# A change to a kernel

A Trainium2 kernel in raw Bass. Each change is traced through the code before it is run; then its result is given, and at the end why.

## The inputs

From the reference program:

~~~python
D_MODEL = 1024
BATCH = 1
SEQ = 256
DEPTH = 2
N_A_LAYERS = DEPTH // 2
N_B_LAYERS = DEPTH - N_A_LAYERS
PLE_DIM = 256
DN_ALPHA = (2.0 * DEPTH) ** 0.25
DN_BETA = (8.0 * DEPTH) ** -0.25
NORM_EPS = 1e-5
ML_HEADS = 8
ML_QK_DIM = D_MODEL // (2 * ML_HEADS)
ML_V_DIM = D_MODEL // ML_HEADS
ML_CHUNK = 64
ML_Q_END = ML_HEADS * ML_QK_DIM
ML_K_END = 2 * ML_HEADS * ML_QK_DIM
ML_V_END = ML_K_END + ML_HEADS * ML_V_DIM
ML_I_END = ML_V_END + ML_HEADS
ML_F_END = ML_I_END + ML_HEADS
ML_IN_COLS = ML_F_END + D_MODEL
MLA_HEADS = 8
MLA_NOPE_DIM = 128
MLA_ROPE_DIM = 64
MLA_V_DIM = 128
MLA_KV_RANK = 256
MLA_Q_RANK = 384
ROPE_THETA = 10000.0
ATTN_BLOCK = 128
PEER_HEADS = 8
PEER_N_KEYS = 128
PEER_N_EXPERTS = PEER_N_KEYS * PEER_N_KEYS
PEER_KEY_DIM = 256
PEER_HALF = PEER_KEY_DIM // 2
PEER_TOPK = 16
PEER_BLOCK = 128
DEPTH_2 = 1
RET_HEADS = 4
RET_QK_DIM = 128
RET_V_DIM = 256
RET_CHUNK = 128
RET_QK_W = RET_HEADS * RET_QK_DIM
RET_V_W = RET_HEADS * RET_V_DIM
def setup_inputs(seed=0):
    out = dict(first_inputs(seed))
    for name, value in second_inputs(seed + 1).items():
        if name != "x":
            out[name + "_2"] = value
    return out
def setup_inputs(seed=0):
    import zlib
    import numpy as np
    out = dict(_drawn_inputs(seed))
    spreads = {}
    factors = {'kv_norm_g': 4.924, 'b_q_norm_g': 6.532, 'na_rel_bias_2': 8.0, 'ffn2_post_norm_2': 3.654}
    for name, (base, spread) in spreads.items():
        noise = np.random.default_rng([zlib.crc32(name.encode()), seed]).standard_normal(out[name].shape)
        drawn = base * np.exp(spread * noise) if base else spread * noise
        out[name] = __import__('jax').numpy.asarray(drawn.astype(out[name].dtype))
    for name, factor in factors.items():
        out[name] = (out[name] * factor).astype(out[name].dtype)
    return out
~~~

## The kernel

This version passes the check below. Parts that the changes do not touch are left out, as marked.

~~~python
from contextlib import ExitStack
import numpy as np
import concourse.bass as bass
from concourse import mybir
P = 128
D = 1024
T = 256
TB = T // P
KC = D // P
RING = 4
BODY = 8
F32 = mybir.dt.float32
# ... lines 13 to 18 left out
AX = mybir.AxisListType.X
ds = bass.ds
LAYERS = 2
DN_ALPHA = (2.0 * LAYERS) ** 0.25
NORM_EPS = 1e-5
RMS_EPS = 1e-6
# ... lines 25 to 32 left out
GATE_ROWS = [slice(0, H8), slice(32, 32 + H8)]
# ... lines 34 to 45 left out
RET_H = 4
# ... lines 47 to 51 left out
STREAM = (
# ... lines 53 to 56 left out
    + [("ffn1_in", 2 * FF_TILES), ("ffn1_out", FF_TILES)]
    + [("rqk", 8), ("rv", 8), ("rg", 8), ("nqk", 8), ("nv", 4), ("g_ret", 8), ("g_na", 8)]
    + [("na_out", 4), ("ret_out", 8), ("mix_out", 8)]
    + [("ffn2_in", 2 * FF_TILES), ("ffn2_out", FF_TILES)]
)
ACC_ORDER = ["a_v", "a_og", "a_out", "v0", "ple_gate0", "kv_q_down", "uq_rope", "up_v", "b_out",
             "v1", "ple_gate1", "ffn1_out", "rqk", "rv", "rg", "nv", "g_ret", "g_na",
             "na_out", "ret_out", "mix_out", "ffn2_out"]
TURN_ORDER = ["ml_out", "ln0_0", "ln0_1", "ln1_0", "ln1_1", "x2", "rqk", "ret"]
LN_TURNS = ["ln0_0", "ln0_1", "ln1_0", "ln1_1"]
SUM_TURNS = ["x1", "merged"]
DIAG_TURNS = LN_TURNS + ["rms1", "rms2", "rms3"]
PAIRED = {"a_out", "v0", "ple_gate0", "v1", "ple_gate1", "ffn1_out", "ret_out", "mix_out", "ffn2_out"}
def starts(items):
    out, at = {}, 0
    for name, n in items:
        out[name] = at
        at += n
# ... lines 75 to 108 left out
SLOT_ORDER = (
# ... lines 110 to 115 left out
    + turn("rms1") + [("ffn1", 2 * FF_TILES)] + turn("rms2") + [("nqk", 8)] + turn("rqk")
# ... lines 117 to 120 left out
SPLIT_STAGES = {"a_qk", "a_v", "a_og", "a_out", "b_out", "wq0", "u0", "v0", "ple_gate0", "kv_q_down", "wq1", "u1", "v1", "ple_gate1", "ffn1_in", "ffn1_out",
                "rqk", "rv", "rg", "nqk", "nv", "g_ret", "g_na", "na_out", "ret_out", "mix_out", "ffn2_in", "ffn2_out"}
# ... lines 123 to 125 left out
TURNED_STAGES = ("a_out", "wq0", "ple_gate0", "kv_q_down", "wq1", "ple_gate1", "ffn1_in", "rqk", "ret_out", "mix_out",
# ... lines 127 to 147 left out
def program(nc, a, out):
    with ExitStack() as ctx:
        def sbuf(name, shape, dt=F32):
            return ctx.enter_context(nc.sbuf_tensor(name, shape, dt))
        def sem(name):
            return ctx.enter_context(nc.semaphore(name))
        ps = ctx.enter_context(nc.psum_tensor("ps", [P, 8, 512], F32))
        ring = sbuf("ring", [P, RING, D])
        big_at = nc.sbuf_base
        big = sbuf("big", [P, EXPERT_TILES * T])
        X = sbuf("X", [P, TB, D])
        w_hi = sbuf("w_hi", [P, 2, D], F32R)
        w_lo = sbuf("w_lo", [P, 2, D], F32R)
        x_parts = sbuf("x_parts", [P, 2, KC, T], F32R)
        x_hi, x_lo = x_parts[:, 0], x_parts[:, 1]
        SC = sbuf("SC", [P, 4096])
        tops = sbuf("tops", [P, 1024])
        ident = sbuf("ident", [P, P])
        iota = sbuf("iota", [P, P])
        zeros = sbuf("zeros", [P, 512], BF16)
        cols = sbuf("cols", [P, 37])
        col = sbuf("col", [P, 6, 16])
# ... lines 170 to 176 stand in the diff
            names = "abcd"[:len(shape)]
            return v.rearrange(f"p ({' '.join(names)}) -> p {' '.join(names)}",
                               **{k: s for k, s in zip(names, shape)})
        def buf(at, *shape):
# ... lines 181 to 183 left out
        def acc_rows(tb):
            return ps[:, 2 * tb:2 * tb + 2, :].rearrange("p a b -> p (a b)")
        def bank(s):
            return ps[:, 4 + s % 4, :]
        rows = SC[:, 2 * 1024:4 * 1024].rearrange("p (r n) -> p r n", r=2)
# ... lines 189 to 207 left out
        halves = [SC[:, 2304 + k * T:2304 + (k + 1) * T].bitcast(U32) for k in range(2)]
# ... lines 209 to 213 left out
            return big[:, at:at + T] if isinstance(turns, int) else big[:, ds(at, T)]
        tiles_hi = sem("tiles_hi")
        tiles_low = [sem("tiles_low_dve"), sem("tiles_low_pool")]
        seconds_here = sem("seconds_here")
        gates_activated = sem("gates_activated")
        gelus_done = sem("gelus_done")
        diag_ready = sem("diag_ready")
        mean_ready = sem("mean_ready")
        inverse_ready = sem("inverse_ready")
        sigmoids_here = sem("sigmoids_here")
        products_here = sem("products_here")
        first_summed = sem("first_summed")
        first_centred = sem("first_centred")
# ... lines 227 to 239 left out
        acc_full = sem("acc_full")
        acc_moved = sem("acc_moved")
        turn_ready = sem("turn_ready")
        act_step = sem("act_step")
        dve_step = sem("dve_step")
        pool_step = sem("pool_step")
        sqrt_wanted = sem("sqrt_wanted")
        sqrt_done = sem("sqrt_done")
# ... lines 248 to 253 left out
        x_rows = sem("x_rows")
# ... lines 255 to 259 left out
        eps_set = sem("eps_set")
# ... lines 261 to 302 left out
        def used(name):
            return slice(0, LATENTS if name == "kv_q_down" else D)
# ... lines 305 to 330 left out
        def acc_here(eng, name, tb=TB - 1):
            eng.wait_ge(acc_full, TB * ACC[name] + tb + 1)
        def acc_gone(eng, name):
            eng.wait_ge(acc_moved, TB * ACC[name] + TB)
        def acc_free(pe, name, tb):
            if ACC[name]:
                pe.wait_ge(acc_moved, TB * (ACC[name] - 1) + tb + 1)
        def head_rows(h):
            return slice(64 * (h % 2), 64 * (h % 2) + 64)
# ... lines 340 to 345 left out
            def wait(self):
                self.eng.wait_ge(self.sem, self.n)
# ... lines 348 to 351 left out
        ml_sig = buf(3 * BK, TB, D)
        ml_raw = buf(4 * BK, TB, H8, 129)
        ml_hn = buf(6 * BK, TB, D)
# ... lines 355 to 362 left out
        ple_sig = buf(3 * BK, TB, D)
        ple_side = buf(4 * BK, TB, D)
# ... lines 365 to 368 left out
        mla_v = buf(3 * BK, TB, D)
# ... lines 370 to 384 left out
        sq_junk = buf(10 * BK, D)
# ... lines 386 to 392 left out
        post_tmp = buf(7 * BK, TB, D)
        rqk = buf(0, TB, 2 * RET_H, 2, 64)
        rqk_rot = buf(BK, TB, 2 * RET_H, 2, 64)
        rqkT = buf(2 * BK, 2 * RET_H, T)
        ret_v = buf(3 * BK, TB, D)
        ret_g = buf(4 * BK, TB, D)
# ... lines 399 to 405 left out
        sig_ret = buf(9 * BK, TB, D)
        sig_na = buf(10 * BK, TB, D)
# ... lines 408 to 418 left out
        merged = buf(0, TB, D)
        merged_tmp = buf(BK, TB, D)
# ... lines 421 to 426 left out
        def _(sp):
            def load(name, w, j):
                i = TILE[name] + j
                if i >= RING:
                    before = TILE_NAMES[i - RING]
                    if before in SPLIT_STAGES:
                        low_here(sp, SPLIT[before] + i - RING - TILE[before])
                    else:
                        sp.wait_ge(tiles_begun, i - RING + 2)
                sp.dma_start(tile(i)[:, 0:w.shape[2]], w[j]).then_inc(tile_landed[i % RING], 16)
            def stream(name, w):
                n, j = w.shape[0], 0
                if n >= 3 * BODY:
# ... lines 440 to 442 left out
                    with sp.Fori(1, looped // BODY, 1) as turns:
                        for j in range(BODY):
                            i = TILE[name] + j
                            low_here(sp, SPLIT[name] + BODY + j - RING, turns - 1)
                            sp.dma_start(tile(i), w[ds(turns * BODY + j, 1), :, :].rearrange("a p n -> p (a n)")
                                         ).then_inc(tile_landed[i % RING], 16)
                    j = looped
                for j in range(j, n):
                    load(name, w, j)
            for name, _ in STREAM:
                stream(name, a[name])
# ... lines 454 to 460 stand in the diff
        def _(pool):
            step = Steps(pool, pool_step)
            nc.gpsimd.memset(zeros[:], 0.0).then_inc(zeros_set, 1)
# ... lines 464 to 469 stand in the diff
                if wait:
                    pool.wait_ge(*wait)
                for r in range(ROW_SETS[k]):
                    pool.dma_start(rows[:, r, :], a[f"rows{k}"][r:r + 1, :].to_broadcast([P, D])).then_inc(rows_in, 16)
# ... lines 474 to 488 left out
            def scale_first(name):
                n = LN_TURNS.index(name)
                pool.wait_ge(rows_in, 16 * sum(ROW_SETS[:n + 1]))
                for f in range(2):
                    at = slice(512 * f, 512 * f + 512)
                    pool.wait_ge(first_centred, 2 * n + f + 1)
                    nc.gpsimd.tensor_tensor(X[:, 0, at], X[:, 0, at], rows[:, 0, at], ALU.mult
                                            ).then_inc(first_scaled, 1)
            def sum_first(name, total, addend):
                n = SUM_TURNS.index(name)
                pool.wait_ge(products_here, 3 * n + 1)
                for f in range(2):
                    at = slice(512 * f, 512 * f + 512)
# ... lines 502 to 505 left out
            for layer in range(LAYERS):
# ... lines 507 to 514 left out
                if not layer:
                    sum_first("x1", X, ple_sig)
# ... lines 517 to 522 left out
            for dst, name in ((ret_cos, "ret_cos"), (ret_sin, "ret_sin"), (na_colmask, "na_colmask"),
                              (ret_logit, "ret_logit"), (ret_up, "ret_up"), (ret_down, "ret_down")):
                src = a[name] if name != "ret_logit" else a[name].to_broadcast([P, 2 * RET_H])
                pool.dma_start(dst, src).then_inc(mix_in, 16)
            take_low(pool, "rqk", 0)
# ... lines 528 to 530 left out
            take_low(pool, "mix_out", 0)
# ... lines 532 to 535 left out
        def _(pe):
            def begins_tile(mm):
                mm.then_inc(tiles_begun, 1)
            def to_acc(name, lhs, n, width=D, here=None):
                halves = [(f, min(512, width - 512 * f)) for f in range((width + 511) // 512)]
                for k in range(n):
# ... lines 542 to 545 left out
                    for tb in range(TB):
                        if k == 0:
                            acc_free(pe, name, tb)
                        for f, cnt in halves:
# ... lines 550 to 559 left out
            def x_hi_of(turn, q):
                pe.wait_ge(x_hi_ready, 4 * PART_TURNS.index(turn) + q + 2)
# ... lines 562 to 611 left out
            def split_wide(name, j, xs, k, first, last, turns=0, width=D, per_tile=1, blocks=None):
                halves = [(f, min(512, width - 512 * f)) for f in range((width + 511) // 512)]
# ... lines 614 to 920 left out
            for q in range(3):
                s = SLOT["rope"] + q
                slot_free(pe, s)
                for c in range(2 if q < 2 else 0):
                    for tb in range(TB):
                        src = q_rot[:, tb].rearrange("p a b c -> p (a b c)")[:, (2 * q + c) * P:(2 * q + c + 1) * P]
                        mm = nc.tensor.transpose(bank(s)[:, (2 * c + tb) * P:(2 * c + tb + 1) * P], src, ident[:])
                for tb in range(TB if q == 2 else 0):
                    src = rope_k2[:, tb].rearrange("p a b c -> p (a b c)")
# ... lines 930 to 1000 left out
            split_to_acc("rqk", turn="rms2")
# ... lines 1002 to 1005 left out
            turn_over("rqk", rqk_rot.rearrange("p t h a b -> p t (h a b)"))
# ... lines 1007 to 1073 left out
            split_to_acc("mix_out", turn="merged")
# ... lines 1075 to 1077 left out
        def _(act):
# ... lines 1079 to 1081 left out
            def sqrt_table():
                S.activation(spare[:], ident[:, 0:1], ACT.Sqrt)
            def square_roots(n, at=0):
                sqrts[0] += 1
                act.wait_ge(sqrt_wanted, sqrts[0])
# ... lines 1087 to 1098 stand in the diff
                S.activation(col[:, 1, tb:tb + 1], mv[:, tb, 1:2], ACT.Sqrt, bias=eps[:, 1:2]).then_inc(sqrt_done, 1)
            def block_diag(name, tb):
                act.wait_ge(inverse_ready, TB * LN_TURNS.index(name) + tb + 1)
                S.mul(diag[:, tb], ident[:], col[:, 1, tb:tb + 1]).then_inc(diag_ready, 1)
            def roots_by_block(name, following):
                n = LN_TURNS.index(name)
                block_root(0)
                act.wait_ge(mean_ready, n + 1)
                for f in range(2):
                    at = slice(512 * f, 512 * f + 512)
                    S.activation(X[:, 0, at], X[:, 0, at], ACT.Identity, bias=col[:, 2, 0:1]).then_inc(first_centred, 1)
                block_diag(name, 0)
                take_high(act, following, 0)
# ... lines 1112 to 1137 left out
            def highs(name, first, last, following=None):
                for j in range(first, last):
                    take_high(act, name, j)
                if following:
                    take_high(act, following, 0)
            def split_from_slots(name, dst, n, first=1, following=None):
                for j in range(first, n + 2):
                    if j < n:
                        take_high(act, name, j)
                    elif j == n and following:
                        take_high(act, following, 0)
# ... lines 1149 to 1155 left out
            def highs_and_seconds(name, n, following=None):
                for j in range(1, n + 2):
                    if j < n:
                        take_high(act, name, j)
                    elif j == n and following:
                        take_high(act, following, 0)
# ... lines 1162 to 1168 left out
            def from_acc(name, dst, func, width=D):
                for tb in range(TB):
                    acc_here(act, name, tb)
                    S.activation(dst(tb), acc_rows(tb)[:, 0:width], func).then_inc(acc_moved, 1)
# ... lines 1173 to 1178 left out
            def log_sigmoid_part(dst, src, tmp):
                step(S.activation(tmp, src, ACT.Abs))
                step.wait()
                step(S.activation(tmp, tmp, ACT.Exp, scale=-1.0))
                step.wait()
                return S.activation(dst, tmp, ACT.Ln, bias=1.0)
# ... lines 1185 to 1189 left out
            split_from_slots("a_qk", ml_qk, 8, first=2, following="a_v")
            act.dma_start(X[:], a["x"]).then_inc(x_in, 16)
            highs("a_v", 1, 4)
            act.wait_ge(gates_scanned, 1)
            S.activation(ml_rows[0:H8, 9, :], ml_rows[0:H8, 8, :], ACT.Exp, scale=-1.0).then_inc(floor_ready, 1)
            highs("a_v", 4, 8, following="a_og")
            for tb in range(TB):
                acc_here(act, "a_v", tb)
                S.copy(ml_v[:, tb, :, 0:P], acc_rows(tb).rearrange("p (h n) -> p h n", h=H8)).then_inc(acc_moved, 1)
            act.wait_ge(gate_cols_ready, 1)
            def ml_decay(h):
# ... lines 1201 to 1204 left out
                step(S.activation(ml_w[:, h % 2, 0:T], bank(s)[:, 0:T], ACT.Exp, scale=-1.0,
                                  bias=gate_cols[:, 0, h:h + 1]))
                step.wait()
                ins = S.activation(ml_w[:, h % 2, T:T + P], bank(s)[:, T:T + P], ACT.Exp, scale=-1.0,
                                   bias=gate_cols[:, 1, h:h + 1])
# ... lines 1210 to 1219 left out
                free(S.copy(ml_raw[:, :, h, :], bank(s).rearrange("p (t n) -> p t n", t=TB)[:, :, 0:129]), s)
            from_acc("a_og", lambda tb: ml_sig[:, tb, :], ACT.Sigmoid)
            act.wait_ge(consts_in, 16 * CONST_LOADS)
            sqrt_table()
# ... lines 1224 to 1230 stand in the diff
                highs_and_seconds(f"wq{layer}", 16)
                highs(f"u{layer}", 0, 2)
                for half in range(2):
                    for tb in range(TB):
                        for g in range(2):
                            s = SLOT[f"scores{layer}"] + 4 * half + 2 * tb + g
                            slot_here(act, s)
                            at = tb * 2048 + (8 * half + 4 * g) * P
# ... lines 1239 to 1249 left out
                def experts_with_gates(j):
# ... lines 1251 to 1256 left out
                    if done:
# ... lines 1258 to 1262 left out
                        act.sem_inc(gelu_ready, 1)
                def keep_gates(n):
                    s = group_slot(layer, n)
                    slot_here(act, s)
                    tiles = slice(after(n) + 1, EXPERT_TILES)
# ... lines 1268 to 1329 left out
                for tb in range(TB):
                    acc_here(act, f"ple_gate{layer}", tb)
                    S.activation(acc_rows(tb), acc_rows(tb), ACT.Sigmoid).then_inc(sigmoids_here, 1)
# ... lines 1333 to 1335 left out
            act.wait_ge(first_summed, 2 * SUM_TURNS.index("x1") + 2)
# ... lines 1337 to 1340 left out
            highs("kv_q_down", 1, 6)
            act.wait_ge(angles_ready, 1)
            S.activation(sincos.rearrange("p a b c -> p (a b c)"), angle.rearrange("p a b c -> p (a b c)"),
                         ACT.Sin).then_inc(sines_ready, 1)
# ... lines 1345 to 1351 stand in the diff
                    step.wait()
                    step(S.activation(sq_junk[:, 0:hi - lo], latent[:, tb, lo:hi], ACT.Square, scale=(hi - lo) ** -0.5,
                                      accum_out=col[:, 2, 2 * tb + k:2 * tb + k + 1]))
                step.wait()
                S.activation(col[:, 1, 2 * tb:2 * tb + 2], col[:, 2, 2 * tb:2 * tb + 2], ACT.Sqrt, bias=eps[:, 1:2]
                             ).then_inc(sqrt_done, 1)
# ... lines 1358 to 1366 left out
            for tb in range(TB):
                acc_here(act, "uq_rope", tb)
                ins = S.copy(q_rope[:, tb].rearrange("p a h c -> p h a c"),
                             acc_rows(tb)[:, 0:512].rearrange("p (h a c) -> p h a c", h=H8, a=2))
                ins.then_inc(acc_moved, 1)
# ... lines 1372 to 1381 left out
            def exponents(name, n, h, dst, parts, scale):
                act.wait_ge(maxima_ready, n + h + 1)
                for tb, (lo, hi) in enumerate(parts):
                    src = bank(SLOT[(name, "scores", h)]) if name == "mla" else na_s[:, h % 2]
                    step(S.activation(dst[:, h % 2, lo:hi], src[:, lo:hi], ACT.Exp, scale=scale,
                                      bias=col[:, 2 + h % 2, 8 + tb:9 + tb],
                                      accum_out=col[:, 4 + h % 2, tb:tb + 1]))
                step.wait()
                act.sem_inc(exps_ready, 1)
# ... lines 1391 to 1429 left out
                highs(f"ffn{n}_out", 1, 4)
                sqrt_table()
                highs(f"ffn{n}_out", 4, FF_TILES)
            def pre_norm(ready):
# ... lines 1434 to 1452 stand in the diff
            log_sigmoid_part(ret_lg[:, 1, :], ret_logit, ret_lg[:, 0, :]).then_inc(logits_ready, 1)
            highs("rqk", 4, 8, following="rv")
            from_acc("rqk", lambda tb: rqk[:, tb].rearrange("p h a b -> p (h a b)"), ACT.Copy)
            highs("rv", 1, 8, following="rg")
            from_acc("rv", lambda tb: ret_v[:, tb, :], ACT.Copy)
            highs("rg", 1, 8, following="nqk")
            from_acc("rg", lambda tb: ret_g[:, tb, :], ACT.Silu)
            highs_and_seconds("nqk", 8, following="nv")
            turned("rqk", rqkT)
# ... lines 1462 to 1467 left out
            highs("nv", 3, 4, following="g_ret")
# ... lines 1469 to 1484 left out
            for h in range(RET_H):
# ... lines 1486 to 1496 left out
                for tb in range(TB):
                    step.wait()
                    step(S.activation(ret_junk, bank(s)[:, tb * T:(tb + 1) * T], ACT.Square,
                                      accum_out=col[:, 3, RET_H * tb + h:RET_H * tb + h + 1]))
                step.wait()
                act.sem_inc(slot_moved[s % 4], 1)
            act.sem_inc(sums_ready, 1)
# ... lines 1504 to 1508 left out
            highs("ret_out", 1, 8, following="mix_out")
            turned_parts("merged")
            highs("mix_out", 1, 4)
# ... lines 1512 to 1521 stand in the diff
            counts = {"sqrt": 0, "rows": 0, "sums": 0}
            V = nc.vector
            def tt(out, x, y, op):
# ... lines 1525 to 1530 left out
            def wait():
                step.wait()
            def by_halves(op):
                for f in range(2):
                    for tb in range(TB):
                        op(tb, slice(512 * f, 512 * f + 512))
                    wait()
                    dve.sem_inc(turn_ready, 1)
            def inverse_roots(n, wanted=True):
                if wanted:
                    wait()
                    dve.sem_inc(sqrt_wanted, 1)
                counts["sqrt"] += 1
                dve.wait_ge(sqrt_done, counts["sqrt"])
                step(V.reciprocal(col[:, 1, 0:n], col[:, 1, 0:n]))
# ... lines 1546 to 1562 left out
            def low_parts(name, first, last, gain=None):
                for q in range(first, last):
                    s = SLOT[f"turn_{name}"] + q
                    dve.wait_ge(x_hi_ready, 4 * PART_TURNS.index(name) + q + 2)
                    if gain is None:
                        c = slice(2 * q, 2 * q + 2)
# ... lines 1569 to 1577 left out
            def lows(name, first, last, following=None):
                for j in range(first, last):
                    take_low(dve, name, j)
                if following:
                    take_low(dve, following, 0)
# ... lines 1583 to 1593 left out
            def rows_here():
                counts["rows"] += 1
                dve.wait_ge(rows_in, 16 * sum(ROW_SETS[:counts["rows"]]))
            def acc_moved_up_to(name, tb):
                dve.wait_ge(acc_moved, TB * ACC[name] + tb + 1)
            def reciprocal_root(at):
                counts["sqrt"] += 1
                dve.wait_ge(sqrt_done, counts["sqrt"])
                step(V.reciprocal(col[:, 1, at:at + 1], col[:, 1, at:at + 1]))
                wait()
            def root_of(tb, at):
                reciprocal_root(at)
                V.tensor_scalar(diag[:, tb], ident[:], col[:, 1, at:at + 1], None, ALU.mult).then_inc(diag_ready, 1)
            def inverse_of(at):
                counts["sqrt"] += 1
                dve.wait_ge(sqrt_done, counts["sqrt"])
                V.reciprocal(col[:, 1, at:at + 1], col[:, 1, at:at + 1]).then_inc(inverse_ready, 1)
            def layer_norm(name, turn):
                for tb, total in enumerate((X[:, 0, :], acc_rows(1))):
                    acc_here(dve, name, tb)
                    ins = V.scalar_tensor_tensor(out=total, in0=X[:, tb, :], scalar=DN_ALPHA, in1=acc_rows(tb),
                                                 op0=ALU.mult, op1=ALU.add)
                    if tb == 0:
                        ins.then_inc(acc_moved, 1)
# ... lines 1618 to 1627 left out
                    dve.sem_inc(sqrt_wanted, 1)
                    if tb == 0:
                        V.tensor_scalar(col[:, 2, 0:1], mv[:, 0, 0:1], -1.0, None, ALU.mult).then_inc(mean_ready, 1)
                rows_here()
                for f in range(2):
                    at = slice(512 * f, 512 * f + 512)
                    V.scalar_tensor_tensor(out=X[:, 1, at], in0=total[:, at], scalar=mv[:, 1, 0:1],
                                           in1=rows[:, 0, at], op0=ALU.subtract, op1=ALU.mult).then_inc(turn_ready, 1)
# ... lines 1636 to 1638 left out
                dve.sem_inc(acc_moved, 1)
            def products(name, here, dst, factor):
                n = SUM_TURNS.index(name)
                for tb, parts in enumerate(((0, D), (0, 512, D))):
                    here(tb)
                    for lo, hi in zip(parts, parts[1:]):
                        V.tensor_tensor(dst[:, tb, lo:hi], acc_rows(tb)[:, lo:hi], factor[:, tb, lo:hi], ALU.mult
                                        ).then_inc(products_here, 1)
                    dve.wait_ge(products_here, 3 * n + 1 + 2 * tb)
                    dve.sem_inc(acc_moved, 1)
            def scaled_rows(turn, tb):
                slot_here(dve, SLOT[f"turn_{turn}"] + 3)
                stt(X[:, tb, :], X[:, tb, :], col[:, 1, tb:tb + 1], rows[:, 1, :], ALU.mult, ALU.add)
                wait()
                if tb == TB - 1:
                    dve.sem_inc(rows_used, 1)
# ... lines 1655 to 1659 left out
            def mean_square_roots(n, width, eps, src=2):
                counts["sums"] += 1
                dve.wait_ge(sums_ready, counts["sums"])
                ts(col[:, 0, 0:n], col[:, src, 0:n], 1.0 / width, eps, ALU.mult, ALU.add)
                inverse_roots(n)
# ... lines 1665 to 1684 stand in the diff
            V.tensor_tensor(x_lo[:], XT, x_hi[:], ALU.subtract).then_inc(xt_split, 1)
            lows("a_qk", 0, 2)
            s = SLOT["gates"]
            slot_here(dve, s)
# ... lines 1689 to 1694 left out
            dve.sem_inc(slot_moved[s % 4], 1)
            dve.sem_inc(gates_split, 1)
# ... lines 1697 to 1712 left out
            dve.sem_inc(gates_scanned, 1)
            lows("a_qk", 7, 8)
            lows("a_v", 0, 8, following="a_og")
# ... lines 1716 to 1719 left out
            dve.sem_inc(slot_moved[s % 4], 1)
            dve.sem_inc(gate_cols_ready, 1)
# ... lines 1722 to 1746 left out
            c16 = lambda k: col[:, k, 0:16].rearrange("p (t h) -> p t h", t=TB)
# ... lines 1748 to 1751 left out
            step(V.reciprocal(col[:, 2, :], col[:, 3, :]))
            wait()
            tt(col[:, 3, :], col[:, 2, :], col[:, 2, :], ALU.mult)
            wait()
            tt(col[:, 4, :], col[:, 3, :], mv[:, :, 1], ALU.mult)
            wait()
            ts(col[:, 0, :], col[:, 4, :], NORM_EPS, None, ALU.add)
            inverse_roots(16)
            tt(col[:, 5, :], col[:, 1, :], col[:, 2, :], ALU.mult)
            wait()
            acc_gone(dve, "a_og")
            def gated_heads(tb, features):
                for h in range(features.start // P, features.stop // P):
                    k = H8 * tb + h
                    at = ml_hn[:, tb, h * P:(h + 1) * P]
                    stt(at, at, col[:, 5, k:k + 1], ml_sig[:, tb, h * P:(h + 1) * P], ALU.mult, ALU.mult)
# ... lines 1768 to 1785 left out
            def routing(layer):
# ... lines 1787 to 1802 left out
                top = col[:, 2, 0:16]
# ... lines 1804 to 1806 left out
                step(V.tensor_scalar(halves[0], fi, 4, None, ALU.logical_shift_right))
                step(V.tensor_scalar(halves[1], fi, 15, None, ALU.bitwise_and))
                wait()
                tt(fv, fv, top[:, :, None].to_broadcast([P, 16, TOPK]), ALU.subtract)
                for k in range(2):
                    step(V.tensor_copy(HL[:, k].rearrange("p t h k -> p (t h k)"), halves[k]))
                wait()
                dve.sem_inc(softmax_wanted, 1)
# ... lines 1815 to 1825 left out
            def gates_from_exps(layer):
                fv = FV.rearrange("p t h k -> p (t h) k")
                dve.wait_ge(softmax_exps, layer + 1)
                step(V.tensor_reduce(col[:, 2, 0:16], fv, AX, ALU.add))
                wait()
                step(V.reciprocal(col[:, 3, 0:16], col[:, 2, 0:16]))
# ... lines 1832 to 1834 left out
                dve.sem_inc(routes_ready, 1)
            def peer(layer):
# ... lines 1837 to 1913 left out
                else:
                    for tb in range(TB):
# ... lines 1916 to 1918 left out
                        dve.sem_inc(acc_moved, 1)
                        V.tensor_tensor(X[:, tb, :], X[:, tb, :], ple_sig[:, tb, :], ALU.add).then_inc(turn_ready, 1)
# ... lines 1921 to 1923 left out
            tt(X[:, 1, :], X[:, 1, :], ple_sig[:, 1, :], ALU.add)
# ... lines 1925 to 1949 left out
            dve.sem_inc(angles_ready, 1)
# ... lines 1951 to 1966 left out
            def latents_of(tb):
                acc_here(dve, "kv_q_down", tb)
                V.tensor_copy(latent[:, tb, :], acc_rows(tb)[:, 0:LATENTS]).then_inc(latents_here, 1)
                dve.wait_ge(latents_here, tb + 1)
                dve.sem_inc(acc_moved, 1)
            def latent_roots(tb):
                counts["sqrt"] += 1
                dve.wait_ge(sqrt_done, counts["sqrt"])
                at = slice(2 * tb, 2 * tb + 2)
                step(V.reciprocal(col[:, 1, at], col[:, 1, at]))
                wait()
                for k in (1, 0):
                    step(V.tensor_scalar(latent_diag[:, tb, k], ident[:], col[:, 1, 2 * tb + k:2 * tb + k + 1], None,
                                         ALU.mult))
                wait()
                dve.sem_inc(latents_ready, 1)
# ... lines 1983 to 1999 left out
            dve.sem_inc(rope_ready, 1)
            def maxima(h, src, parts, scale):
                for tb, (lo, hi) in enumerate(parts):
                    step(V.tensor_reduce(col[:, 2 + h % 2, 10 + tb:11 + tb], src[:, lo:hi], AX, ALU.max))
                wait()
                ts(col[:, 2 + h % 2, 8:10], col[:, 2 + h % 2, 10:12], -scale, None, ALU.mult)
                wait()
                dve.sem_inc(maxima_ready, 1)
            def normalise(n, h, p, parts):
                dve.wait_ge(exps_ready, n + h + 1)
                step(V.reciprocal(col[:, 4 + h % 2, 2:4], col[:, 4 + h % 2, 0:2]))
                wait()
                for tb, (lo, hi) in enumerate(parts):
                    ts(p[:, h % 2, lo:hi], p[:, h % 2, lo:hi], col[:, 4 + h % 2, 2 + tb:3 + tb], None, ALU.mult)
                wait()
                dve.sem_inc(probs_ready, 1)
# ... lines 2016 to 2022 left out
            def mla_probs(h):
                normalise(0, h, mla_p, parts)
                dve.sem_inc(slot_moved[SLOT[("mla", "scores", h)] % 4], 1)
# ... lines 2026 to 2040 left out
            def ffn(n):
                base, looped = SLOT[f"ffn{n}"], 2 * FF_TILES // BODY
                def product(j, turns=0):
                    at = slice(j, j + 1) if isinstance(turns, int) else ds(turns * 4 + j, 1)
# ... lines 2045 to 2065 left out
                        pair(j, turns - 1)
                for j in range(4 * looped, FF_TILES):
                    pair(j)
                lows(f"ffn{n}_out", 1, FF_TILES)
# ... lines 2070 to 2076 stand in the diff
            dve.wait_ge(mix_in, 16 * 6)
            dve.wait_ge(logits_ready, 1)
            ts(ret_lg[:, 2, :], ret_logit, 0.0, None, ALU.min)
            dve.wait_ge(na_bias_in, 64)
            for tb in range(TB):
                v = na_bias[:, tb].rearrange("p h r c -> p (h r) c")
                tt(v, v, na_colmask[:, None, :].to_broadcast([P, 32, 64]), ALU.add)
                lows("rqk", 5 + 2 * tb, min(7 + 2 * tb, 8))
# ... lines 2085 to 2087 left out
            acc_gone(dve, "rqk")
            for tb in range(TB):
                bc = lambda v: v[:, None, :].to_broadcast([P, 2 * RET_H, 64])
                rotate(rqk_rot[:, tb, :, 0, :], rqk_rot[:, tb, :, 1, :], rqk[:, tb, :, 0, :], rqk[:, tb, :, 1, :],
# ... lines 2092 to 2095 left out
            dve.sem_inc(turn_ready, 2)
# ... lines 2097 to 2099 left out
            turned("rqk", rqkT)
            lows("nv", 1, 2)
            nparts = ((0, T), (T, 2 * T))
            def na_max(h):
# ... lines 2104 to 2111 left out
                dve.sem_inc(slot_moved[s % 4], 1)
# ... lines 2113 to 2119 left out
            lows("nv", 2, 4, following="g_ret")
# ... lines 2121 to 2129 left out
            def ret_exponent(h):
# ... lines 2131 to 2135 left out
                dve.sem_inc(decay_wanted, 1)
            ret_exponent(0)
            for h in range(RET_H):
# ... lines 2139 to 2148 left out
                dve.sem_inc(slot_moved[s % 4], 1)
# ... lines 2150 to 2156 left out
            mean_square_roots(2 * RET_H, T, RMS_EPS, src=3)
            acc_gone(dve, "rg")
            def gated_retention(tb, features):
                if tb == 0 and features.start:
                    take_low(dve, "na_out", 3)
                for h in range(features.start // T, features.stop // T):
                    k = RET_H * tb + h
                    stt(ret_y[:, tb, h, :], ret_y[:, tb, h, :], col[:, 1, k:k + 1],
# ... lines 2165 to 2167 left out
            acc_here(dve, "na_out", 0)
            V.tensor_tensor(merged[:, 0, :], sig_na[:, 0, :], acc_rows(0), ALU.mult).then_inc(acc_moved, 1)
            low_parts("ret", 0, 1)
            acc_here(dve, "na_out", 1)
            V.tensor_tensor(merged[:, 1, :], sig_na[:, 1, :], acc_rows(1), ALU.mult).then_inc(acc_moved, 1)
            low_parts("ret", 1, 4)
            lows("ret_out", 1, 8)
# ... lines 2175 to 2185 stand in the diff
def wide(w):
    return np.ascontiguousarray(w.reshape(-1, P, w.shape[1]))
def by_feature(v):
# ... lines 2189 to 2216 left out
def layout(i):
    w, wmix = i["a_w_in"][0], i["w_mix_in_2"][0]
    gate_w = np.zeros((D, GATE_WIDTH), w.dtype)
    for g, at in enumerate(GATE_ROWS):
        gate_w[:, at] = w[:, 2048 + g * H8:2048 + (g + 1) * H8]
    kv_up, uq = i["kv_w_up"].reshape(KV_RANK, H8, 2 * P), i["b_w_uq"][0].reshape(Q_RANK, H8, P + ROPE)
    at = np.clip(np.arange(64)[None, :] - np.arange(64)[:, None] + 15, 0, 30)
    m = {
# ... lines 2225 to 2234 left out
        "up_k": wide(kv_up[:, :, 0:P].reshape(KV_RANK, D)), "up_v": wide(kv_up[:, :, P:].reshape(KV_RANK, D)),
        "uq_nope": wide(uq[:, :, 0:P].reshape(Q_RANK, D)), "uq_rope": wide(uq[:, :, P:].reshape(Q_RANK, 512)),
        "b_out": wide(i["b_w_out"][0]),
        "rqk": wide(wmix[:, 0:1024]), "rv": wide(wmix[:, 1024:2048]), "rg": wide(wmix[:, 2048:3072]),
        "nqk": tall(wmix[:, 3072:4096]),
        "nv": np.ascontiguousarray(wmix[:, 4096:4608].reshape(4, 2, P, 512).transpose(0, 2, 1, 3)).reshape(4, P, D),
        "g_ret": wide(wmix[:, 4608:5632]), "g_na": wide(wmix[:, 5632:6656]),
        "ret_out": wide(i["w_ret_out_2"][0]), "na_out": wide(i["w_na_out_2"][0]),
        "mix_out": wide(i["w_mix_out_2"][0]),
# ... lines 2244 to 2246 left out
    for n in (1, 2):
        t = tall(i[f"ffn{n}_w_in_2"][0])
        m[f"ffn{n}_in"] = np.stack([t[:FF_TILES], t[FF_TILES:]], axis=1).reshape(2 * FF_TILES, P, D)
        m[f"ffn{n}_out"] = wide(i[f"ffn{n}_w_out_2"][0])
    for l in range(LAYERS):
        m[f"p{l}"] = by_feature(i["p"][l, 0])
        m[f"wq{l}"] = tall(i["peer_w_q"][l])
        m[f"keys{l}"] = np.ascontiguousarray(
            i["peer_sub_keys"][l].reshape(2, KC, P, P).transpose(0, 3, 1, 2)).reshape(2, P, D)
        m[f"u{l}"] = np.ascontiguousarray(
            i["peer_u"][l].reshape(EXPERT_TILES, P, KC, P).transpose(0, 3, 2, 1)).reshape(EXPERT_TILES, P, D)
        m[f"v{l}"] = i["peer_v"][l].reshape(EXPERT_TILES, P, D)
        m[f"ple_proj{l}"] = wide(i["ple_w_proj"][l])
        m[f"ple_gate{l}"] = wide(i["ple_w_gate"][l])
    rows = [(i["ln_g"][l, k], i["ln_b"][l, k]) for l in range(LAYERS) for k in range(2)]
    rows += [(i[n][0],) for n in ("ffn1_post_norm_2", "mix_post_norm_2", "ffn2_post_norm_2")]
    for k, r in enumerate(rows):
        m[f"rows{k}"] = np.stack(r)
    return m
def kernel(**inputs):
# ... lines 2267 to 2272 left out
    out = nc.dram_tensor("out", (1, T, D), F32, kind="ExternalOutput").ap()
# ... lines 2274 to 2276 left out
~~~

## The check

Each version is built for the chip and then run in the instruction-level simulator with its race detector on. The run must end, and the outputs must be finite and agree with the reference within bounds. A version can fail by a data race, a semaphore race, a deadlock, NaN or inf, wrong values, a read of memory that it has not written, or a refusal by the build. The simulator fills memory that was never written with NaN and refuses most reads of bytes that still belong to an earlier tile. The race detector takes semaphore waits and drains, with what follows from them, as order. Queue order serves between TensorE's matmuls and transposes, except in the row-tile case below; on another engine it does not order a compute instruction's write after an earlier compute instruction's read, whatever the distance. It also counts as data races, when nothing orders them, two engines on one PSUM bank and 32-partition quadrant, reads included; two matmuls from different row tiles of one tiling mode into one bank and quadrant; and two Pool instructions in which different Q7 cores both read or both write the same 16 partitions, the cores being counted from each operand's start partition. A wait on an engine's compute instruction covers its earlier compute instructions. Most reads of SBUF or PSUM bytes last written under another tensor's name are refused, padding included.

## Change 1, to the kernel above

~~~diff
--- before.py
+++ after.py
@@ -170,7 +170,7 @@
         stats = sbuf("stats", [P, 16, 6])
         mv = sbuf("mv", [P, 16, 2])
         spare = sbuf("spare", [P, 1])
-        eps = sbuf("eps", [P, 2])
+        eps = sbuf("eps", [P, 3])
         def shaped(v, *shape):
             if len(shape) == 1:
                 return v
@@ -454,7 +454,7 @@
             for tb in range(TB):
                 for f in range(2):
                     at = slice(512 * f, 512 * f + 512)
-                    sp.wait_ge(x_rows, 2 * TB + 2 * tb + f + 1)
+                    sp.wait_ge(x_rows, 4 * TB + 2 * tb + f + 1)
                     sp.dma_start(out[:, tb, at], X[:, tb, at]).then_inc(stored, 16)
             sp.wait_ge(stored, 32 * TB)
         @block.gpsimd
@@ -464,6 +464,7 @@
             nc.gpsimd.memset(ml_v[:, :, :, 128:129], 1.0).then_inc(ones_set, 1)
             nc.gpsimd.memset(eps[:, 0:1], RMS_EPS).then_inc(eps_set, 1)
             nc.gpsimd.memset(eps[:, 1:2], NORM_EPS).then_inc(eps_set, 1)
+            nc.gpsimd.memset(eps[:, 2:3], 4.0 * RMS_EPS).then_inc(eps_set, 1)
             def load_rows(k, wait=None):
                 if k:
                     pool.wait_ge(rows_used, k)
@@ -1087,12 +1088,12 @@
                 S.activation(col[:, 1, at:at + n], col[:, 0, at:at + n], ACT.Sqrt).then_inc(sqrt_done, 1)
             def sigmoid_table():
                 S.activation(spare[:], ident[:, 0:1], ACT.Sigmoid)
-            def rms_root(src, at):
+            def rms_root(src, at, half=False):
                 step.wait()
                 step(S.activation(sq_junk, src, ACT.Square, accum_out=col[:, 2, at:at + 1]))
                 step.wait()
-                S.activation(col[:, 1, at:at + 1], col[:, 2, at:at + 1], ACT.Sqrt, scale=1.0 / D, bias=eps[:, 0:1]
-                             ).then_inc(sqrt_done, 1)
+                S.activation(col[:, 1, at:at + 1], col[:, 2, at:at + 1], ACT.Sqrt, scale=(4.0 if half else 1.0) / D,
+                             bias=eps[:, 2:3] if half else eps[:, 0:1]).then_inc(sqrt_done, 1)
             def block_root(tb):
                 sqrts[0] += 1
                 act.wait_ge(sqrt_wanted, sqrts[0])
@@ -1224,7 +1225,7 @@
             square_roots(16)
             turned_parts("ml_out", GAIN_ML)
             highs("a_out", 1, 8)
-            act.wait_ge(eps_set, 2)
+            act.wait_ge(eps_set, 3)
             roots_by_block("ln0_0", "wq0")
             def peer(layer):
                 turned_parts(f"ln{layer}_0")
@@ -1345,7 +1346,7 @@
             highs("kv_q_down", 6, 7)
             sqrt_table()
             highs("kv_q_down", 7, 8)
-            act.wait_ge(eps_set, 2)
+            act.wait_ge(eps_set, 3)
             for tb in range(TB):
                 act.wait_ge(latents_here, tb + 1)
                 for k, (lo, hi) in enumerate(((0, KV_RANK), (KV_RANK + ROPE, LATENTS))):
@@ -1434,19 +1435,19 @@
                 for tb in range(TB):
                     act.wait_ge(*ready(tb))
                     rms_root(X[:, tb, :], TB + tb)
-            def post_norm(name, following=None):
+            def post_norm(name, following=None, half=False):
                 for tb in range(TB):
                     acc_here(act, name, tb)
-                    rms_root(acc_rows(tb), tb)
+                    rms_root(acc_rows(tb), tb, half)
                     if tb == 0 and following:
                         take_high(act, following, 0)
             sqrt_table()
-            act.wait_ge(eps_set, 2)
+            act.wait_ge(eps_set, 3)
             pre_norm(lambda tb: (turn_ready, 2 * TURN["x2"] + tb + 1))
             turned_parts("rms1", GAIN_FFN1)
             ffn(1)
-            post_norm("ffn1_out", "rqk")
-            pre_norm(lambda tb: (x_rows, tb + 1))
+            post_norm("ffn1_out", "rqk", half=True)
+            pre_norm(lambda tb: (x_rows, 2 * tb + 2))
             turned_parts("rms2", GAIN_MIX)
             act.wait_ge(mix_in, 16 * 6)
             highs("rqk", 1, 4)
@@ -1512,10 +1513,10 @@
             sqrt_table()
             highs("mix_out", 4, 8)
             post_norm("mix_out", "ffn2_in")
-            pre_norm(lambda tb: (x_rows, TB + tb + 1))
+            pre_norm(lambda tb: (x_rows, 2 * TB + 2 * tb + 2))
             turned_parts("rms3", GAIN_FFN2)
             ffn(2)
-            post_norm("ffn2_out")
+            post_norm("ffn2_out", half=True)
         @block.vector
         def _(dve):
             step = Steps(dve, dve_step)
@@ -1665,20 +1666,18 @@
             def pre_norm():
                 for tb in range(TB):
                     root_of(tb, TB + tb)
-            def post_norm(name, weight, halves=False):
+            def post_norm(name):
                 for tb in range(TB):
-                    reciprocal_root(tb)
                     if tb == 0:
                         rows_here()
-                    for f in range(2 if halves else 1):
-                        at = slice(512 * f, 512 * f + 512) if halves else slice(0, D)
-                        step(V.scalar_tensor_tensor(out=post_tmp[:, tb, at], in0=acc_rows(tb)[:, at],
-                                                    scalar=col[:, 1, tb:tb + 1], in1=rows[:, 0, at],
-                                                    op0=ALU.mult, op1=ALU.mult))
-                        wait()
-                        V.scalar_tensor_tensor(out=X[:, tb, at], in0=post_tmp[:, tb, at], scalar=weight,
+                    acc_here(dve, name, tb)
+                    step(V.tensor_tensor(post_tmp[:, tb, :], acc_rows(tb), rows[:, 0, :], ALU.mult))
+                    reciprocal_root(tb)
+                    dve.sem_inc(acc_moved, 1)
+                    for f in range(2):
+                        at = slice(512 * f, 512 * f + 512)
+                        V.scalar_tensor_tensor(out=X[:, tb, at], in0=post_tmp[:, tb, at], scalar=col[:, 1, tb:tb + 1],
                                                in1=X[:, tb, at], op0=ALU.mult, op1=ALU.add).then_inc(x_rows, 1)
-                    dve.sem_inc(acc_moved, 1)
                 dve.sem_inc(rows_used, 1)
             dve.wait_ge(gate_w_in, 48)
             dve.wait_ge(x_hi_ready, 1)
@@ -2070,7 +2069,7 @@
             pre_norm()
             turned_parts("rms1", GAIN_FFN1)
             ffn(1)
-            post_norm("ffn1_out", 0.5)
+            post_norm("ffn1_out")
             pre_norm()
             turned_parts("rms2", GAIN_MIX)
             lows("rqk", 1, 5)
@@ -2175,11 +2174,11 @@
             products("merged", lambda tb: acc_here(dve, "ret_out", tb), merged_tmp, sig_ret)
             turned_parts("merged")
             lows("mix_out", 1, 8)
-            post_norm("mix_out", 1.0)
+            post_norm("mix_out")
             pre_norm()
             turned_parts("rms3", GAIN_FFN2)
             ffn(2)
-            post_norm("ffn2_out", 0.5, True)
+            post_norm("ffn2_out")
 def tall(w):
     n = w.shape[1] // P
     return np.ascontiguousarray(w.reshape(KC, P, n, P).transpose(2, 1, 0, 3)).reshape(n, P, D)
~~~

### Trace

1. The hunks, in order.
- `eps` grows from `[P, 2]` to `[P, 3]`; Pool memsets `eps[:, 2:3]` with one more `eps_set` increment.
- SP's final stores wait for `x_rows >= 4 * TB + 2 * tb + f + 1`.
- ACT `rms_root` gains `half`: scale `4/D`, bias `eps[:, 2:3]`.
- Three `act.wait_ge(eps_set, ...)` go from 2 to 3.
- ACT `post_norm` passes `half=True` for `ffn1_out` and `ffn2_out`; the two `pre_norm` thresholds on `x_rows` become `2 * tb + 2` and `2 * TB + 2 * tb + 2`.
- DVE `post_norm` is rewritten: `acc_here`, then `tensor_tensor(post_tmp, acc_rows(tb), rows[:, 0, :])`, then `reciprocal_root`, `acc_moved`, and two half-row updates of `X`, each incrementing `x_rows`. It touches PSUM banks `2*tb` and `2*tb+1`, `post_tmp`, `col[:, 1, tb]`, `rows`, `rows_used`.
- The three DVE calls drop `weight` and `halves`.

2. `eps` and `eps_set`. Pool now makes three increments, one per memset, and every printed ACT wait asks for 3. Is `eps[:, 2:3]` written before its first read? Its first read is the Sqrt in `rms_root(..., half=True)` under `post_norm("ffn1_out", ...)`, which stands after `act.wait_ge(eps_set, 3)` in ACT's stream. A value of 3 is the total, so only all three memsets meet it. The tensor grows by 4 bytes per partition, too little for a space sum.

3. Arithmetic. Old: `X += weight * (acc * r * g)` with `r = 1/sqrt(ss/D + RMS_EPS)`. New with `half`: the root is `sqrt(4*ss/D + 4*RMS_EPS) = 2*sqrt(ss/D + RMS_EPS)`, whose reciprocal is `r/2`, and `X += (acc * g) * (r/2)`. That equals weight 0.5. For `mix_out`, `half` is false, which gives weight 1.0. The values agree up to rounding.

4. `x_rows` counts, with `TB = 2`. Each DVE `post_norm` now increments 4 times.
- `ffn1_out`: tb 0 gives 1, 2; tb 1 gives 3, 4. ACT waits `2*tb + 2` = 2, 4.
- `mix_out`: 5, 6, then 7, 8. ACT waits `4 + 2*tb + 2` = 6, 8.
- `ffn2_out`: 9, 10, 11, 12. SP waits `8 + 2*tb + f + 1` = 9, 10, 11, 12, each matching the half it stores.
All printed increments come from DVE, whose queue the Trainium skill, page "PSUM — Partial Sum Buffer", calls strict FIFO. Each threshold names one instruction and all are reached. Lines left out may hold other waits on `x_rows`; none is printed.

5. `acc_moved` counts. It is still one increment per tb, 2 per name, so `acc_free` thresholds `TB * (ACC[name] - 1) + tb + 1` stay valid. The increment moved earlier. Are both PSUM readers finished when PE is released? `reciprocal_root` waits on `sqrt_done`, which follows ACT's Square through `step.wait()` in `rms_root`. Its closing `wait()` on `dve_step` covers the earlier `tensor_tensor`, which is itself a `step`. Only then comes `dve.sem_inc(acc_moved, 1)`, so PE's next write to those banks is ordered after both reads.

6. `post_tmp`, `col[:, 1, tb]` and `rows`.
- The `scalar_tensor_tensor` reads `post_tmp[:, tb, at]` and `col[:, 1, tb:tb + 1]`, both written on DVE before the `wait()` in `reciprocal_root`. That wait orders the read after the writes.
- `post_tmp[:, tb, :]` is written whole, 1024 columns, before either half is read.
- `rows_here()` precedes the first read of `rows[:, 0, :]`. The last read is the `tensor_tensor` of tb 1, covered by the `wait()` of `reciprocal_root(1)`, and `dve.sem_inc(rows_used, 1)` comes later.
- `post_tmp` is `buf(7 * BK, TB, D)` and is now written before `sqrt_done`, after `acc_here` only. Earlier users of that part of `big` stand in lines left out, so this is not decided here.
- Operands of the new `tensor_tensor`: one PSUM input, one SBUF input, SBUF output, all fp32 from partition 0. One PSUM tensor input on VectorE is allowed.

7. The PSUM readers of `acc_rows(tb)`. `acc_rows(tb)` is `ps[:, 2 * tb:2 * tb + 2, :]`: banks 0 and 1 for tb 0, banks 2 and 3 for tb 1, all 128 partitions.
- In the old code DVE ran `reciprocal_root(tb)` first. Its `dve.wait_ge(sqrt_done, counts["sqrt"])` was met by ACT's Sqrt, which came after `step.wait()` on the Square that reads `acc_rows(tb)`. DVE's PSUM read therefore followed ACT's.
- In the new code ACT runs `acc_here(act, name, tb)`, then `step.wait()` on its own `act_step`, then `S.activation(sq_junk, src, ACT.Square, ...)` with `src = acc_rows(tb)`.
- DVE runs `rows_here()`, `acc_here(dve, name, tb)`, then `V.tensor_tensor(post_tmp[:, tb, :], acc_rows(tb), rows[:, 0, :], ALU.mult)`. The wait on `sqrt_done` now comes after this read.

8. Is there any order between those two reads? First trip, `ffn1_out`, `ACC` index 11: both engines wait `acc_full >= 2*11 + 0 + 1 = 23`.
- ACT before DVE would need DVE to wait on something ACT increments after the Square. Before its read DVE waits on `rows_in`, from Pool DMAs gated by DVE's own earlier `rows_used`, and on `acc_full`, from PE. Neither follows the Square, since the Square itself waits for 23. The first ACT increment visible to DVE afterwards is `sqrt_done`, waited on after the read.
- DVE before ACT would need ACT to wait on something DVE increments after the `tensor_tensor`. Between `acc_here` and the Square, ACT has only `step.wait()` on `act_step`.
So banks 0 and 1 are read by ScalarE and VectorE, in all four quadrants, released by the same semaphore value with no edge between them.

9. Remaining trips. For tb 1, threshold 24, banks 2 and 3: DVE's read follows `sqrt_done` of tb 0 only, and ACT's Square for tb 1 comes after that increment. ACT's `take_high(act, following, 0)` body is left out, but DVE's `tensor_tensor` for tb 1 still precedes the wait for the tb 1 root. `mix_out` (index 20, thresholds 41, 42) and `ffn2_out` (index 21, thresholds 43, 44) repeat the tb 0 pattern. The Trainium skill, page "PSUM — Partial Sum Buffer", states that two different engines on one bank and quadrant at once raise a collision, a ScalarE read with a VectorE read included, and that colliding readers mostly get wrong data. The check counts this pair as a data race, reads included.

10. Deadlock. DVE's new `acc_here` waits on PE, which needs only `acc_moved` from the previous name and the low parts that DVE issues before `post_norm`. ACT's root needs nothing from DVE's `post_norm`. ACT's `pre_norm` waits for 2 and 4, which DVE reaches after roots that ACT has already issued. No cycle forms.

11. Weighing. The `eps` column, the arithmetic, the `x_rows` thresholds and the `acc_moved` count all close, and the build has legal operands. The early write of `post_tmp` is open only through unprinted lines and would itself be an ordering matter. The fault shown by printed lines is the unordered pair of PSUM reads in steps 7 and 8, missing an edge on every schedule. It is first met at `post_norm("ffn1_out")`, tb 0, banks 0 and 1, between ACT's Square and DVE's `tensor_tensor`. The forecast is a data race reported as a PSUM bank conflict.

Verdict before the run: it fails with a data race (chance of passing: 3 in 100).

### Result

The version failed with a data race.

~~~text
PsumBankConflict: PSUM bank conflict (core 0): Activation READ(ps) and the earlier DVE READ(ps) both use PSUM bank 0, partitions 0-31, and nothing orders them: the earlier instruction is DVE instruction #2493 and engine Activation is only synchronized with DVE instructions through #2492.
Prior Instruction I-23634 : DVE TensorTensor wait:S[acc_full]>=23 out=[dt.float32@big_set+14336:[[32768, 128], [1, 1024]]] in=[dt.float32@ps_set:[[4096, 128], [1, 1024]], dt.float32@SC_set+2048:[[4096, 128], [1, 1024]]] op=AluOpType.mult  update:S[dve_step]++1
Current Instruction I-19205 : ACT Activation wait:S[act_step]>=34 out=[dt.float32@big_set+20480:[[32768, 128], [1, 1024]], dt.float32@col_set+32:[[96, 128], [1, 1]]] in=[dt.float32@ps_set:[[4096, 128], [1, 1024]], 0, 1, 0] func=ActivationFunctionType.Square  update:S[act_step]++1
~~~

## Trying a fix

Step 8 found this fault: DVE I-23634, waiting on `acc_full` 23, is the `post_tmp` multiply for tb 0; ACT I-19205 is the Square. Both read PSUM bank 0. A signal after the Square supplies the edge; gating on `sqrt_done` would forgo overlap with the Sqrt.

~~~diff
--- before.py
+++ after.py
@@ -253,4 +253,5 @@
         rows_used = sem("rows_used")
         x_rows = sem("x_rows")
+        squares_read = sem("squares_read")
         p_in = sem("p_in")
         rope_in = sem("rope_in")
@@ -1089,8 +1090,10 @@
             def sigmoid_table():
                 S.activation(spare[:], ident[:, 0:1], ACT.Sigmoid)
-            def rms_root(src, at, half=False):
+            def rms_root(src, at, half=False, squared=None):
                 step.wait()
                 step(S.activation(sq_junk, src, ACT.Square, accum_out=col[:, 2, at:at + 1]))
                 step.wait()
+                if squared is not None:
+                    act.sem_inc(squared, 1)
                 S.activation(col[:, 1, at:at + 1], col[:, 2, at:at + 1], ACT.Sqrt, scale=(4.0 if half else 1.0) / D,
                              bias=eps[:, 2:3] if half else eps[:, 0:1]).then_inc(sqrt_done, 1)
@@ -1439,5 +1442,5 @@
                 for tb in range(TB):
                     acc_here(act, name, tb)
-                    rms_root(acc_rows(tb), tb, half)
+                    rms_root(acc_rows(tb), tb, half, squares_read)
                     if tb == 0 and following:
                         take_high(act, following, 0)
@@ -1521,5 +1524,5 @@
         def _(dve):
             step = Steps(dve, dve_step)
-            counts = {"sqrt": 0, "rows": 0, "sums": 0}
+            counts = {"sqrt": 0, "rows": 0, "sums": 0, "squares": 0}
             V = nc.vector
             def tt(out, x, y, op):
@@ -1672,4 +1675,6 @@
                         rows_here()
                     acc_here(dve, name, tb)
+                    counts["squares"] += 1
+                    dve.wait_ge(squares_read, counts["squares"])
                     step(V.tensor_tensor(post_tmp[:, tb, :], acc_rows(tb), rows[:, 0, :], ALU.mult))
                     reciprocal_root(tb)
~~~

ACT increments the new semaphore after its wait on each post-norm Square, and DVE waits for that count before reading the same banks. Three calls with two blocks give six increments and six waits, in the same order. ACT needs nothing from that DVE read before signalling, so no cycle arises. One more semaphore and left-out waits on `x_rows` remain small risks; the earlier `post_tmp` write now also follows the Square. Chance of passing: 88 in 100.

The patched version passed the check.

With the missing edge supplied, the check met no other fault; the patched version was not run on a chip. The patch cures it: DVE's multiply can still overlap ACT's Sqrt. What it gives up is overlap with the Square of the same block, which splitting both reads by bank and ordering them bank by bank could partly keep. No run tested `mix_out` or `ffn2_out` alone.

## Why change 1 failed

The rule is in the message and in the Trainium skill, page "PSUM — Partial Sum Buffer": two engines on one bank and quadrant at once collide, two reads included. Before the change `reciprocal_root(tb)` stood ahead of DVE's read, and its `sqrt_done` wait supplied the order. A chip would be harmed whenever the two reads are in one bank and quadrant at the same time (not run).

The trace in hindsight. Steps 7 and 8 decided it, and the message confirms them. One clause is too narrow: step 10 says PE needs only `acc_moved` and DVE's low parts, but `ffn1_out` is in `SPLIT_STAGES` and ACT also takes its high parts (`highs(f"ffn{n}_out", ...)`). ACT issues those before its `post_norm`, so they add no cycle. For `mix_out`, Pool also takes a low part (`take_low(pool, "mix_out", 0)`). Step 9's tb 1 case and step 10's claim of no cycle rested partly on the left-out body of `take_high` and the left-out lines of `Steps`. Step 6 left the early write of `post_tmp` open: the patched version still writes it before `sqrt_done`, though now after the Square, and the check did not object there. The patch leaves step 4's `x_rows` thresholds and the `eps_set` waits as the change set them.

To carry over. When a VectorE read of PSUM is moved ahead of a wait to overlap with ScalarE work, check whether that wait was what ordered it after ScalarE's read of the same bank. Two accesses by different engines, reads included, that one semaphore value releases can collide unless they use different banks or quadrants, or waits or drains order one after the other.
